# A change to a kernel

A Trainium2 kernel in raw Bass. Each change is traced through the code before it is run; then its result is given, and at the end why.

## The inputs

From the reference program:

~~~python
D_MODEL = 1024
BATCH = 1
SEQ = 4096
DEPTH = 1
CHUNK = 64
PLE_DIM = 256
GLA_HEADS = 4
GLA_DK = 64
GLA_DV = 128
GLA_WIDTH = GLA_HEADS * GLA_DV
GLA_QK = GLA_HEADS * GLA_DK
GATE_RANK = 16
GATE_TAU = 16.0
CONV_WIDTH = 512
CONV_K = 3
D_MIX = GLA_WIDTH + CONV_WIDTH
SPLITS = [GLA_QK, GLA_QK, GLA_WIDTH, GLA_WIDTH, GATE_RANK,
          CONV_WIDTH, CONV_WIDTH, CONV_WIDTH, CONV_WIDTH]
D_IN = int(sum(SPLITS))
EPS = 1e-6
kernel_name = "hybrid_gla_shortconv_block"
_drawn_inputs = setup_inputs
def setup_inputs(seed: int = 0) -> dict:
    key = jax.random.key(seed)
    ks = jax.random.split(key, 16)
    f32 = jnp.float32
    x = jax.random.normal(ks[0], (BATCH, SEQ, D_MODEL), f32)
    p = jax.random.normal(ks[1], (DEPTH, BATCH, SEQ, PLE_DIM), f32)
    norm_w = 1.0 + 0.02 * jax.random.normal(ks[2], (DEPTH, D_MODEL), f32)
    w_in = jax.random.normal(ks[3], (DEPTH, D_MODEL, D_IN), f32) * D_MODEL ** -0.5
    w_alpha_up = jax.random.normal(ks[4], (DEPTH, GATE_RANK, GLA_QK), f32) * GATE_RANK ** -0.5
    b_alpha = 0.5 + 0.1 * jax.random.normal(ks[5], (DEPTH, GLA_QK), f32)
    gla_norm_w = 1.0 + 0.02 * jax.random.normal(ks[6], (DEPTH, GLA_DV), f32)
    conv_w = jax.random.normal(ks[7], (DEPTH, CONV_K, CONV_WIDTH), f32) * CONV_K ** -0.5
    conv_b = 0.02 * jax.random.normal(ks[8], (DEPTH, CONV_WIDTH), f32)
    w_out = jax.random.normal(ks[9], (DEPTH, D_MIX, D_MODEL), f32) * D_MIX ** -0.5
    w_ple = jax.random.normal(ks[10], (DEPTH, PLE_DIM, D_MODEL), f32) * PLE_DIM ** -0.5
    w_ple_gate = jax.random.normal(ks[11], (DEPTH, D_MODEL, D_MODEL), f32) * D_MODEL ** -0.5
    b_ple_gate = 0.02 * jax.random.normal(ks[12], (DEPTH, D_MODEL), f32)
    final_norm_w = 1.0 + 0.02 * jax.random.normal(ks[13], (D_MODEL,), f32)
    return {"x": x, "p": p, "norm_w": norm_w, "w_in": w_in, "w_alpha_up": w_alpha_up,
            "b_alpha": b_alpha, "gla_norm_w": gla_norm_w, "conv_w": conv_w, "conv_b": conv_b,
            "w_out": w_out, "w_ple": w_ple, "w_ple_gate": w_ple_gate, "b_ple_gate": b_ple_gate,
            "final_norm_w": final_norm_w}
def setup_inputs(seed=0):
    import zlib
    import numpy as np
    out = dict(_drawn_inputs(seed))
    spreads = {}
    factors = {'norm_w': 2.899,
     'b_alpha': 3.218,
     'gla_norm_w': 178.832,
     'conv_b': 67.267,
     'b_ple_gate': 200.0,
     'final_norm_w': 20.592,
     'w_ple_gate': 30.256,
     'p': 7.363,
     'w_ple': 7.373}
    for name, (base, spread) in spreads.items():
        noise = np.random.default_rng([zlib.crc32(name.encode()), seed]).standard_normal(out[name].shape)
        drawn = base * np.exp(spread * noise) if base else spread * noise
        out[name] = __import__('jax').numpy.asarray(drawn.astype(out[name].dtype))
    for name, factor in factors.items():
        out[name] = (out[name] * factor).astype(out[name].dtype)
    return out
~~~

## The kernel

This version passes the check below. Parts that the changes do not touch are left out, as marked.

~~~python
from contextlib import ExitStack
import concourse.bass as bass
from concourse import mybir
P = 128
D_MODEL, SEQ = 1024, 4096
TB = 512
NB = SEQ // TB
KT = D_MODEL // P
HEADS, DK, DV = 4, 64, 128
QK, RANK, CHUNK = HEADS * DK, 16, 64
KA = QK + RANK
TT = TB // P
NCH = TB // CHUNK
PLE_K = 2
UP = 96
# ... lines 16 to 18 left out
HALF_A, HALF_B = slice(0, TB // 2), slice(TB // 2, TB)
BIG = D_MODEL * 4
ROW = TB * 4
# ... lines 22 to 26 left out
LOG_EXP = "natural_log_exp_and_others"
V_NORM, V_GLA, V_CW, V_CB, V_BG, V_FIN = 0, 8, 9, 21, 25, 33
N_VEC = 41
# ... lines 30 to 32 left out
P1, P6, P7, P2, P5, P3, P4 = range(7)
NP = NB // 2
STEPS = 3 * NP
CONV_STEPS = 2 * NP
Q11, Q12, Q21, Q22 = range(4)
OPERAND = (Q11, Q11, Q12, Q21, Q11, Q22, Q21)
A_BANK = (2, 0, 1, 5)
C_BANK = (6, 3, 4, 7)
CC, CU, GC, CB = range(4)
HT = TB // 2
# ... lines 43 to 48 stand in the diff
MAIN = (0, 1, 2)
O_BANK = (3, 4)
DS_BANK = (5, 6)
SMALL = 7
STAT = 5
H_SCALED, H_DONE = 1, 2
TILES = {GLA: 14}
# ... lines 56 to 62 stand in the diff
          out, y_scratch, h_scratch, n_scratch, w_scratch, g_scratch):
    with ExitStack() as ctx:
        def sb(name, shape, dt=F32):
            return ctx.enter_context(nc.sbuf_tensor(name, shape, dt))
        def sem(name):
# ... lines 68 to 70 left out
        ps = [ctx.enter_context(nc.psum_tensor(f"bank{i}", [P, 512], F32)) for i in range(8)]
# ... lines 72 to 74 left out
        XH = sb("XH", [P, KT, TB], F32R)
        xl_at = (nc.sbuf_base + 31) // 32 * 32
        XL = sb("XL", [P, KT, TB], F32R)
        XHg = over("XHg", [P, 2, 4, HT], xh_at, F32R)
        XLg = over("XLg", [P, 2, 4, HT], xl_at, F32R)
        WPH = over("WPH", [P, PLE_K, KT, P], xh_at + 4 * ROW, F32R)
        WPL = over("WPL", [P, PLE_K, KT, P], xl_at + 4 * ROW, F32R)
        at = (nc.sbuf_base + 31) // 32 * 32
        sb("region", [P, 78080 // 4])
        vec = sb("vec", [P, N_VEC])
        eps = sb("eps", [P, 1])
        mask_at = (nc.sbuf_base + 31) // 32 * 32
        mask = sb("mask", [P, P + 2])
        ones = sb("ones", [P, P], F32R)
# ... lines 89 to 91 left out
        WC = over("WC", [P, 7, 4, 2, 4, P], w_at, F32R)
        VH = over("VH", [P, 4, KT, P], w_at, F32R)
        VL = over("VL", [P, 4, KT, P], w_at + 4 * BIG, F32R)
        KAH = over("KAH", [P, KT, KA], w_at + 8 * BIG, F32R)
        KAL = over("KAL", [P, KT, KA], w_at + 8 * BIG + KT * KA * 4, F32R)
        qg_at = w_at + 8 * BIG + 2 * KT * KA * 4
        QG = over("QG", [P, 6, 2, KT, P], qg_at, F32R)
        L = over("L", [P, TT, QK], qg_at + 12 * BIG)
        v_sb = over("v_sb", [P, TT, HEADS * DV], qg_at + 13 * BIG)
        bias = over("bias", [P, QK], qg_at + 15 * BIG)
# ... lines 102 to 106 left out
        raws = (raw, raw_odd)
# ... lines 108 to 156 left out
        acc = over("acc", [P, 2, TB], at + 29 * ROW)
        total = over("total", [P, TB], at + 31 * ROW)
        total_lo = over("total_lo", [P, TB], at + 31 * ROW, F32R)
        total_hi = over("total_hi", [P, TB], at + 32 * ROW, F32R)
        R_out = over("R_out", [P, TB], at + 33 * ROW)
        p_raw = over("p_raw", [P, PLE_K, TB], at + 34 * ROW)
        PL = over("PL", [P, PLE_K, TB], at + 34 * ROW, F32R)
# ... lines 164 to 179 left out
        first_sq, first_sum, first_mean, first_root = (sem(f"first_{i}") for i in ("sq", "sum", "mean", "root"))
# ... lines 181 to 226 left out
        prep_stored = [sem(f"prep_stored{i}") for i in range(6)]
# ... lines 228 to 247 left out
        rows_stored = [sem(f"rows_stored{i}") for i in range(8)]
# ... lines 249 to 252 left out
        gx_lo = sem("gx_lo")
        g_prod = sem("g_prod")
        g_copied = sem("g_copied")
        g_sum = sem("g_sum")
# ... lines 257 to 260 left out
        g_sq = sem("g_sq")
        g_acc = sem("g_acc")
        g_t1, g_t2, g_t3, g_t4 = (sem(f"g_t{i}") for i in (1, 2, 3, 4))
        out_sum = sem("out_sum")
        out_sum_hi = sem("out_sum_hi")
        out_split = sem("out_split")
        out_mean = sem("out_mean")
        out_root = sem("out_root")
        out_rstd = sem("out_rstd")
        out_norm = sem("out_norm")
# ... lines 271 to 323 left out
        h_count = 16 * NB * KT // 8
# ... lines 325 to 340 left out
        def square_place(b, u):
            if u in FIRST_SQUARE:
                return acc[:, RESULT[u // 2][0]]
            return osq[:, ADDED.index(u) % 2]
        def wait_prepared(eng, phases):
            for i in range(6):
                if phases < 4:
                    eng.wait_ge(prep_stored[i], 16 * 4 * phases * PREP_STORES[i])
                else:
                    eng.wait_ge(prep_stored[i], 16 * 4 * (3 * PREP_STORES[i] + LATE_STORES[i]))
        block = ctx.enter_context(nc.Block())
        @block.sync
        def _(sp):
# ... lines 354 to 359 left out
            def store_heads(b):
                for h in range(HEADS):
                    sp.wait_ge(head_step, 2 * (4 * b + h) + H_DONE)
                    tokens = slice(h % 2 * TB // 2, (h % 2 + 1) * TB // 2)
                    sp.dma_start(y_scratch[b, :, h // 2 * 2:h // 2 * 2 + 2, tokens],
# ... lines 365 to 374 left out
            def load_weights(ph, i):
                sp.dma_start(WC[:, i].bitcast(F32), w_scratch[ph, i].rearrange("p (q h k c) -> p q h k c", q=4, h=2, k=4)
                             ).then_inc(w_chunk[i], 16)
            def first_weights():
# ... lines 379 to 384 left out
                load_weights(0, P2)
                wait_tile(sp, GLA, NB - 1, 11)
                load_weights(0, P5)
                wait_tile(sp, GLA, NB - 1, 13)
                load_weights(0, P3)
                sp.wait_ge(ds_done, NCH * NB)
                sp.wait_ge(gm_done, NB)
                load_weights(0, P4)
            def next_weights(g, i):
                if g % NP < NP - 1:
# ... lines 395 to 403 stand in the diff
                sp.dma_start(y_scratch[2 * (g % NP) + t, :, 4 + 2 * (g // NP) + jj], y_sb[:, n % 2]).then_inc(
                    y_stored[n % 2], 16)
            def conv(g):
                if g > 0:
                    store_y(g - 1, 2, 1, 0)
# ... lines 409 to 412 left out
                next_weights(g, P2)
                store_y(g, 0, 0, 0)
                next_weights(g, P5)
                next_weights(g, P3)
                store_y(g, 1, 0, 1)
                next_weights(g, P4)
# ... lines 419 to 425 left out
            def store_h(n):
                b, m = tile_of(n)
                sp.wait_ge(c_out, c_count(CONV_STEPS) + n + 1)
                sp.dma_start(h_scratch[b, :, m], xt[:, n % 8]).then_inc(rows_stored[n % 8], 16)
                if n + 6 < 16 * NP:
                    if n >= 2:
                        sp.wait_ge(rows_stored[(n + 6) % 8], 16 * ((n + 6) // 8))
                    load_xt(n + 6)
            def out_proj(g):
# ... lines 435 to 440 left out
                if g == STEPS - 1:
# ... lines 442 to 449 left out
                if g == STEPS - 1:
                    sp.wait_ge(sx_lo, 2 * (7 * g + P5 + 1))
                    for c in range(8):
                        sp.wait_ge(rows_stored[c], 16 * 2 * (NP - 1))
# ... lines 454 to 467 left out
            def store_out(b, odd):
                for c in range(4):
                    sp.wait_ge(out_norm, 8 * b + 2 * c + 2)
                    sp.dma_start(out[b, :, 2 * c:2 * c + 2], raws[odd][:, 2 * c:2 * c + 2]).then_inc(
                        rows_stored[c], 16)
            def gate(b):
                if b == 0:
                    for c in range(8):
                        sp.wait_ge(rows_stored[c], h_count)
                else:
                    store_out(b - 1, (b - 1) % 2)
                if b < NB - 1:
                    if b > 0:
                        for c in range(4):
                            sp.wait_ge(rows_stored[c], h_count + 16 * b)
                    load_raw(raws[(b + 1) % 2], h_scratch[b + 1], NB + b + 1)
# ... lines 484 to 494 left out
            sp.dma_start(vec[:], vectors).then_inc(consts_loaded, 16)
            sp.dma_start(mask[:], masks[:, 0:P + 2]).then_inc(consts_loaded, 16)
            sp.dma_start(ident[:], masks[:, P + 2:]).then_inc(consts_loaded, 16)
            sp.dma_start(bias[:], b_alpha).then_inc(consts_loaded, 16)
# ... lines 499 to 507 left out
            first_weights()
            store_heads(NB - 1)
            for g in range(CONV_STEPS):
                conv(g)
            for g in range(CONV_STEPS, STEPS):
# ... lines 513 to 521 stand in the diff
            pool.memset(eps[:], EPS).then_inc(memsets, 1)
            pool.memset(hist[:, NCH - 1], 0.0).then_inc(memsets, 1)
            for pair in range(2):
                pool.memset(q_diag[pair][:], 0.0).then_inc(memsets, 1)
            pool.memset(wup_raw[:], 0.0).then_inc(memsets, 1)
# ... lines 527 to 537 left out
            for n in range(N_W):
# ... lines 539 to 556 left out
                elif n < W_Q:
                    hi, lo = VH[:, n - W_V], VL[:, n - W_V]
                    src = source_tile.rearrange("p (k c) -> p k c", k=KT)
# ... lines 560 to 566 left out
                else:
                    pool.tensor_scalar(hi, src, 1.0, 0.0, ALU.mult, ALU.add).then_inc(w_hi, 1)
# ... lines 569 to 576 left out
            def split(n, ph, q, made, i, j, hi_before):
                buf, hi = buffers_of(ph)
                if hi_before > 0:
                    pool.wait_ge(prep_stored[5], 16 * hi_before)
                pool.tensor_scalar(hi[:], buf[:, j], 1.0, 0.0, ALU.mult, ALU.add).then_inc(prep_done, 1)
                pool.wait_ge(prep_done, 18 * n + made + 1)
                part = slice(2 * q * TB, 2 * q * TB + TB)
                pool.dma_start(w_scratch[ph, i, :, part], hi[:].bitcast(F32)).then_inc(prep_stored[5], 16)
# ... lines 585 to 587 left out
                pool.dma_start(w_scratch[ph, i, :, part], buf[:, j]).then_inc(prep_stored[j], 16)
            def prep_load(ph, q):
# ... lines 590 to 592 left out
                if n > 0:
                    pool.wait_ge(prep_stored[0], 16 * n)
                    pool.wait_ge(prep_stored[1], 16 * n)
                    pool.wait_ge(prep_stored[2], 16 * 2 * n)
                    pool.wait_ge(prep_stored[3], 16 * 2 * n)
# ... lines 598 to 601 left out
            def prep_part(ph, q, i):
                n = 4 * ph + q
                if i == 0:
                    pool.wait_ge(prep_loaded[0], 16 * (n + 1))
                    pool.wait_ge(prep_loaded[1], 16 * (n + 1))
                    if n > 0:
                        pool.wait_ge(prep_stored[4], 16 * n)
# ... lines 609 to 613 left out
                elif i == 2:
                    pool.wait_ge(prep_stored[2], 16 * (2 * n + 1))
# ... lines 616 to 619 left out
                elif i == 4:
                    pool.wait_ge(prep_stored[3], 16 * (2 * n + 1))
# ... lines 622 to 627 left out
            def late_load(q):
# ... lines 629 to 633 left out
                else:
                    pool.wait_ge(prep_stored[2], 16 * (24 + 2 * q))
                    pool.wait_ge(prep_stored[3], 16 * (24 + q))
                pool.dma_start(PB_late[:, 0:2], first.rearrange("p (h c) -> p h c", h=2)).then_inc(prep_loaded[0], 16)
                pool.dma_start(PB_late[:, 2:4], second.rearrange("p (h c) -> p h c", h=2)).then_inc(prep_loaded[1], 16)
            def late_part(q, i):
                made = 12 * q
                if i == 0:
                    pool.wait_ge(prep_loaded[0], 16 * (12 + q + 1))
                    pool.wait_ge(prep_loaded[1], 16 * (12 + q + 1))
                    if q > 0:
                        pool.wait_ge(prep_stored[4], 16 * (12 + q))
# ... lines 646 to 648 left out
                elif i == 1:
                    pool.wait_ge(prep_stored[2], 16 * (24 + 2 * q + 1))
# ... lines 651 to 664 left out
            def piece(n, src, raw_buf, hi_buf, hi_dst, lo_dst):
# ... lines 666 to 669 left out
                pool.tensor_scalar(hi_buf, raw_buf, 1.0, 0.0, ALU.mult, ALU.add).then_inc(tile_split, 1)
# ... lines 671 to 684 left out
            def prep_tile(m):
                if m == 0:
                    wait_prepared(pool, 4)
                columns = slice(m * D_MODEL, (m + 1) * D_MODEL)
# ... lines 689 to 700 left out
            def load_quadrant(g, quadrant):
                half, t = quadrant // 2, quadrant % 2
                b = 2 * (g % NP) + t
# ... lines 704 to 709 left out
            def difference(g, a, b, made):
                for h in range(2):
                    k = slice(2 * h, 2 * h + 2)
# ... lines 713 to 720 left out
            load_quadrant(0, Q21)
            for g in range(STEPS):
                s = 7 * g
                pool.wait_ge(rq_loaded[Q12], 16 * (g + 1))
# ... lines 725 to 735 stand in the diff
                pool.wait_ge(t4_made, 2 * (g + 1))
                difference(g, Q11, Q11, t1_made)
                if g == STEPS - 1:
                    continue
                if g == CONV_STEPS - 1:
                    for c in range(2):
                        pool.wait_ge(y_stored[c], y_count(NP + 1))
# ... lines 743 to 747 left out
                split_waits(s + P5)
                load_quadrant(g + 1, Q11)
                if g in GATE_SLOTS:
                    gate_parts(g, 1)
                split_waits(s + P3)
                pool.wait_ge(t1_made, 2 * (g + 1))
                load_quadrant(g + 1, Q22)
                if g in GATE_SLOTS:
                    gate_parts(g, 2)
                split_waits(s + P4)
                load_quadrant(g + 1, Q21)
        @block.tensor
        def _(pe):
            def big_tile(phase, b, i, acc_ap, products, after=None, waits=None):
# ... lines 762 to 765 left out
                for k in range(KT):
# ... lines 767 to 781 left out
                    mm = nc.tensor.matmul(acc_ap, hl[0], hl[1], start=False, stop=(k == KT - 1))
                    if last:
                        mm.then_inc(x_free, 1)
                    elif k == KT - 1:
                        mm.then_inc(tile_done[phase], 1)
# ... lines 787 to 818 left out
            def v_tile(b, t, after=None):
# ... lines 820 to 823 left out
                bank = main_bank(b, v_place(b, t))[:, :].rearrange("p (s c) -> p s c", s=4)
# ... lines 825 to 830 left out
            def pair_out(b, pair, c):
# ... lines 832 to 836 left out
                bank = ps[O_BANK[half]][:].rearrange("p (h c t) -> p h c t", h=2, c=NCH // 2)
                mm = nc.tensor.matmul(bank[:, :, c % (NCH // 2)], hist[:, c, pair], q_diag[pair][:, c],
                                      start=True, stop=True)
                if c % (NCH // 2) == NCH // 2 - 1:
                    mm.then_inc(o_done, 1)
# ... lines 842 to 855 left out
            def turn_a(b):
# ... lines 857 to 861 left out
                for t in range(TT):
                    mm = nc.tensor.transpose(ps[SMALL][0:UP, t * P:t * P + P], a_rep[:, t], ident[:])
                mm.then_inc(aT_done, 1)
            def logits(b, i):
                for t in range(2 * i, 2 * i + 2):
                    mm = nc.tensor.matmul(ps[SMALL][:, (t % 2) * QK:(t % 2) * QK + QK],
                                          aT[:, t * P:t * P + P], wup[:], start=True, stop=True)
                mm.then_inc(z_done, 1)
# ... lines 870 to 873 left out
            def chunk_sums(b):
                for f in range(2):
                    for t in range(TT):
                        mm = nc.tensor.matmul(ps[SMALL][:, f * NCH + 2 * t:f * NCH + 2 * t + 2],
                                              L[:, t, f * P:f * P + P], member, start=True, stop=True)
                mm.then_inc(gm_done, 1)
            def increments(b, group):
                for h in range(HEADS):
                    for ch in range(GROUP * group, GROUP * group + GROUP):
                        rows = slice(CHUNK * (ch % 2), CHUNK * (ch % 2) + CHUNK)
                        mm = nc.tensor.matmul(
# ... lines 885 to 887 left out
                        if h == HEADS - 1:
                            mm.then_inc(ds_done, 1)
# ... lines 890 to 967 left out
            def stage_of(g, i, hook):
                s = 7 * g + i
                for q in range(4):
                    if g % NP == 0 and q == 0:
                        pe.wait_ge(w_chunk[i], 16 * (g // NP + 1))
                    bank = ps[(A_BANK if i in (P1, P6, P7, P4) else C_BANK)[q]]
                    wait_bank(g, i, q)
                    for k in range(4):
                        if q == 0 and k % 2 == 0:
                            pe.wait_ge(sx_hi, 2 * s + k // 2 + 1)
                        xh, xl = XH[:, slot(s) + k], XL[:, slot(s) + k]
                        nc.tensor.matmul(bank[:], WC[:, i, q, 0, k], xh, start=(k == 0 and i in (P1, P2, P5)),
                                         stop=False, skip_group_check=True)
                        nc.tensor.matmul(bank[:], WC[:, i, q, 1, k], xh, start=False, stop=False,
                                         skip_group_check=True)
                        if q == 0 and k % 2 == 0:
                            pe.wait_ge(sx_lo, 2 * s + k // 2 + 1)
                        mm = nc.tensor.matmul(bank[:], WC[:, i, q, 0, k], xl, start=False, stop=(k == 3),
                                              skip_group_check=True)
                        if q == 3:
                            mm.then_inc(sx_free, 1)
                        elif k == 3:
                            mm.then_inc(product_done, 1)
                        if hook is not None:
                            hook(16 * i + 4 * q + k)
            def wait_bank(g, i, q):
# ... lines 994 to 1016 left out
                elif i == P2:
                    pe.wait_ge(c_out, c12(g - 1, q))
                elif i == P5:
                    pe.wait_ge(c_out, c11(g, q))
                elif i == P3:
# ... lines 1022 to 1038 left out
            def wait_out_read(bank):
                if bank in A_BANK:
                    pe.wait_ge(c_out, c21(STEPS - 1, A_BANK.index(bank)))
                else:
                    pe.wait_ge(c_out, c12(STEPS - 1, C_BANK.index(bank)))
            def gate_product(b, i):
                z = 7 * b + i
                banks = GATE_A if i in (P1, P6, P7, P4) else GATE_C
                for q in range(4):
                    if b == 0 and q == 0:
                        pe.wait_ge(w_chunk[i], 16 * 4)
                    if q % 2 == 0:
                        wait_gate_bank(b, i, q // 2)
                    if q == 0:
# ... lines 1053 to 1067 stand in the diff
                    wait_out_read((GATE_A if i == P1 else GATE_C)[pair])
                elif i == P1:
                    pe.wait_ge(g_sig, 8 * (b - 1) + 7 + pair)
                elif i == P2:
                    pe.wait_ge(g_sum, 6 * (b - 1) + 5 + pair)
# ... lines 1073 to 1076 left out
                elif i == P5:
                    pe.wait_ge(g_sum, 6 * b + 1 + pair)
                elif i == P3:
                    pe.wait_ge(g_sum, 6 * b + 3 + pair)
                else:
                    pe.wait_ge(g_copied, 6 * b + 5 + pair)
            def ple_unit(b, u):
                n = 8 * b + u
                if n == 0:
                    pe.wait_ge(wp_loaded, 32)
                if u == 0:
                    pe.wait_ge(p_hi, b + 1)
                    pe.wait_ge(p_lo, b + 1)
                if n < 3:
                    wait_out_read(PLE_BANK[n])
                else:
                    pe.wait_ge(g_scaled, n - 2)
                t, half = RESULT[u // 2]
                tokens = slice(t * HT, t * HT + HT)
                for j in range(2):
                    m = 4 * half + 2 * (u % 2) + j
                    acc_ap = ps[PLE_BANK[n % 3]][:, j * HT:j * HT + HT]
                    for k in range(PLE_K):
                        nc.tensor.matmul(acc_ap, WPH[:, k, m], PH[:, k, tokens], start=(k == 0), stop=False)
                        nc.tensor.matmul(acc_ap, WPL[:, k, m], PH[:, k, tokens], start=False, stop=False)
                        mm = nc.tensor.matmul(acc_ap, WPH[:, k, m], PL[:, k, tokens], start=False,
                                              stop=(k == PLE_K - 1))
                mm.then_inc(ple_done, 1)
            def gate(b):
                gate_product(b, P1)
                gate_product(b, P6)
# ... lines 1108 to 1127 stand in the diff
            first_mean_of(HALF_A).then_inc(first_mean, 1)
            pe.wait_ge(suffix_ready, 1)
            over_blocks(pe, gla, apart=2)
            for g in range(STEPS):
# ... lines 1132 to 1138 stand in the diff
                for k in range(KT):
                    act.wait_ge(n_ready, 8 * step + k + 1)
                    if not (isinstance(step, int) and step == 0):
                        act.wait_ge(x_free, 8 * (step - 1) + k + 1)
                    nc.scalar.activation(XH[:, k], src[:, k], ACT.Copy).then_inc(x_hi, 1)
# ... lines 1144 to 1154 left out
            def x_rms(s):
                act.wait_ge(x_mean, s + 1)
                nc.scalar.activation(R[:], ps[SMALL][:], ACT.Ln, bias=eps[:], scale=1.0 / D_MODEL).then_inc(
                    x_root, 1)
                act.wait_ge(x_root, s + 1)
                nc.scalar.activation(R[:], R[:], ACT.Exp, scale=-0.5).then_inc(x_rstd, 1)
# ... lines 1161 to 1165 left out
            def first_rms(half, mean, root, rstd):
                act.wait_ge(mean, 1)
                nc.scalar.activation(R[:, half], ps[SMALL][:, half], ACT.Ln, bias=eps[:], scale=1.0 / D_MODEL
                                     ).then_inc(root, 1)
                act.wait_ge(root, 1)
                nc.scalar.activation(R[:, half], R[:, half], ACT.Exp, scale=-0.5).then_inc(rstd, 1)
            def evacuate(b, i, dst, src, func=ACT.Copy, scale=1.0):
                wait_tile(act, GLA, b, i)
                nc.scalar.activation(dst, src, func, scale=scale).then_inc(evacuated, 1)
            def ka_out(b, t):
# ... lines 1176 to 1179 left out
                bank = ps[MAIN[ka_place(b, t) % 3]]
# ... lines 1181 to 1188 left out
            def q_out(b, t):
# ... lines 1190 to 1192 left out
                for odd in range(2):
                    rows = slice(DK * odd, DK * odd + DK)
                    mm = nc.scalar.activation(
                        q_diag[t][rows, :, odd], ps[MAIN[(8 + t) % 3]][rows, :].rearrange("p (c t) -> p c t", c=NCH),
                        ACT.Copy, scale=DK ** -0.5)
                mm.then_inc(evacuated, 1)
# ... lines 1199 to 1208 left out
            def head_rms(b, h):
# ... lines 1210 to 1212 left out
                nc.scalar.activation(rt[:], ps[SMALL][:], ACT.Ln, bias=eps[:], scale=1.0 / DV).then_inc(
                    head_root, 1)
                act.wait_ge(head_root, 4 * b + h + 1)
                nc.scalar.activation(rt[:], rt[:], ACT.Exp, scale=-0.5).then_inc(head_rstd, 1)
# ... lines 1217 to 1221 left out
            def log_sigmoid(b):
                act.wait_ge(z_neg, b + 1)
                nc.scalar.activation(tmp[:], tmp[:], ACT.Exp).then_inc(z_exp, 1)
            def log_sigmoid_ln(b):
                act.wait_ge(z_exp, b + 1)
                nc.scalar.activation(tmp[:], tmp[:], ACT.Ln, bias=1.0).then_inc(z_log, 1)
            def decay_out(b, i):
                act.wait_ge(cum_done, 2 * b + i + 1)
                nc.scalar.activation(tmp[:, i], ps[SMALL][:], ACT.Exp).then_inc(decay, 1)
            def gamma_out(b):
# ... lines 1232 to 1234 left out
                nc.scalar.activation(gamma[:].rearrange("p f c -> p (f c)"), ps[SMALL][:, 0:2 * NCH],
                                     ACT.Exp).then_inc(gamma_ready, 1)
# ... lines 1237 to 1332 left out
            def last_low(g):
                wait_product(act, 7 * g + P4, CC)
                act.wait_ge(u_made, 3 * (g + 1))
                nc.scalar.activation(ccs[:], ps[A_BANK[CC]][:], ACT.Copy).then_inc(low_out, 1)
                wait_product(act, 7 * g + P4, GC)
# ... lines 1338 to 1390 left out
            def gate_hi(z):
# ... lines 1392 to 1405 left out
                if z < 2:
                    act.wait_ge(sx_free, 4 * (7 * STEPS - 1))
                else:
                    act.wait_ge(g_prod, 4 * (z - 1))
                nc.scalar.activation(XHg[:, z % 2], gate_operand(z), ACT.Copy).then_inc(gx_hi, 1)
            def gate_copy(b, i, pair):
                act.wait_ge(g_prod, 4 * (7 * b + i) + 2 * pair + 2)
                if i == P7:
                    act.wait_ge(g_sum, 6 * b + 1 + pair)
                elif b == 0:
                    act.wait_ge(xt_e, 12 * NP)
                elif i == P1:
                    act.wait_ge(g_sum, 6 * (b - 1) + 3 + pair)
                else:
                    act.wait_ge(g_sum, 6 * (b - 1) + 5 + pair)
                nc.scalar.activation((EBg if i == P6 else EAg)[:, pair], ps[GATE_A[pair]][:], ACT.Copy).then_inc(
                    g_copied, 1)
            def sigmoid(b, u):
                n = 8 * b + u
                tile = gt[:, n % 3]
                if u < 6:
                    act.wait_ge(g_sum, 6 * b + u + 1)
                    src = tile
                else:
                    act.wait_ge(g_prod, 4 * (7 * b + P4) + 2 * (u - 6) + 2)
                    act.wait_ge(g_mixed, n - 2)
                    src = ps[GATE_A[u - 6]][:]
                half = RESULT[u // 2][1]
                for j in range(2):
                    m = 4 * half + 2 * (u % 2) + j
                    mm = nc.scalar.activation(two(tile)[:, j], two(src)[:, j], ACT.Sigmoid,
                                              bias=vec[:, V_BG + m:V_BG + m + 1])
                mm.then_inc(g_sig, 1)
            def gate_square(b, u):
                act.wait_ge(g_mixed, 8 * b + u + 1)
                if u in FIRST_SQUARE:
                    if b > 0:
                        act.wait_ge(out_sum, b)
                else:
                    n = 6 * b + ADDED.index(u)
                    if n >= 2:
                        act.wait_ge(g_acc, n - 1)
                nc.scalar.activation(two(square_place(b, u)), unit_view(raws[b % 2], u), ACT.Square).then_inc(g_sq, 1)
            def gate(b):
# ... lines 1450 to 1456 left out
                gate_hi(z + P2)
                split_p_hi(b)
                if b > 0:
                    nc.scalar.preload_act_table_set(LOG_EXP)
                    out_rms(b - 1)
                gate_hi(z + P5)
                sigmoid(b, 0)
                gate_copy(b, P7, 0)
                sigmoid(b, 1)
                gate_copy(b, P7, 1)
                gate_hi(z + P3)
                gate_square(b, 0)
                gate_square(b, 1)
                sigmoid(b, 2)
                sigmoid(b, 3)
                gate_hi(z + P4)
                gate_square(b, 2)
# ... lines 1474 to 1488 stand in the diff
                    out_root, 1)
                act.wait_ge(out_root, b + 1)
                nc.scalar.activation(R_out[:], R_out[:], ACT.Exp, scale=-0.5).then_inc(out_rstd, 1)
            def value_hi(tiles):
                for i in tiles:
                    act.wait_ge(early_loaded[2 + i], 16)
                    nc.scalar.activation(VH[:, i], early_v[i].rearrange("p (k c) -> p k c", k=KT), ACT.Copy).then_inc(
                        v_hi, 1)
            act.wait_ge(memsets, 5)
            nc.scalar.preload_act_table_set(LOG_EXP)
            first_square(HALF_A, first_loaded, range(KT), first_sq)
# ... lines 1500 to 1507 left out
            for k in range(KT):
# ... lines 1509 to 1513 left out
            for k in range(KT):
# ... lines 1515 to 1517 left out
            act.wait_ge(up_loaded, 48)
            nc.scalar.activation(wup[:], wup_raw[:], ACT.Copy).then_inc(up_hi, 1)
            over_blocks(act, gla, apart=2)
            for g in range(STEPS):
                step(g)
            for b in range(NB):
                gate(b)
            out_rms(NB - 1)
        @block.vector
        def _(dve):
            def split_lo(step, src, ks=range(KT)):
                for k in ks:
                    dve.wait_ge(x_hi, 8 * step + k + 1)
                    nc.vector.tensor_tensor(XL[:, k], src[:, k], XH[:, k].bitcast(F32), ALU.subtract).then_inc(
                        x_lo, 1)
# ... lines 1533 to 1542 left out
            def normalise(step, ks):
                for k in ks:
                    if k % 2 == 0:
                        dve.wait_ge(raw_loaded[k // 2], 16 * (step + 1))
                    nc.vector.scalar_tensor_tensor(out=raw[:, k], in0=raw[:, k],
                                                   scalar=vec[:, V_NORM + k:V_NORM + k + 1], in1=R[:],
                                                   op0=ALU.mult, op1=ALU.mult).then_inc(n_ready, 1)
# ... lines 1550 to 1553 left out
            def head(b, h):
                n = 4 * b + h
                pair, half = h // 2, h % 2
                tokens = slice(half * TB // 2, (half + 1) * TB // 2)
# ... lines 1558 to 1561 left out
                nc.vector.scalar_tensor_tensor(out=y_sb[:, h % 2], in0=ps[O_BANK[h % 2]][:],
                                               scalar=vec[:, V_GLA:V_GLA + 1], in1=rt[:],
                                               op0=ALU.mult, op1=ALU.mult).then_inc(head_step, 1)
                dve.wait_ge(head_step, 2 * n + H_SCALED)
                dve.wait_ge(evacuated, 14 * b + 12 + 2 * pair)
                nc.vector.tensor_tensor(flat, flat, sg[:, 2 * pair:2 * pair + 2, tokens], ALU.mult).then_inc(
# ... lines 1568 to 1573 left out
            def add_bias(b, i):
# ... lines 1575 to 1577 left out
                nc.vector.tensor_tensor(L[:, 2 * i:2 * i + 2], ps[SMALL][:].rearrange("p (t c) -> p t c", t=2),
                                        bias[:].unsqueeze(1).broadcast_to([P, 2, QK]), ALU.add).then_inc(z_ready, 1)
            def minus_abs(b):
# ... lines 1581 to 1584 left out
                nc.vector.scalar_tensor_tensor(out=tmp[:].rearrange("p i c -> p (i c)"), in0=z, scalar=-1.0,
                                               in1=z, op0=ALU.mult, op1=ALU.min).then_inc(z_neg, 1)
# ... lines 1587 to 1601 left out
            def decay_k(b, i):
                dve.wait_ge(decay, 2 * b + i + 1)
                k = ka_sb[:, 2 * i:2 * i + 2, 0:QK]
                nc.vector.tensor_tensor(k, k, tmp[:, i].rearrange("p (t c) -> p t c", t=2), ALU.mult).then_inc(
                    kdec, 1)
            def state(b, ch):
# ... lines 1608 to 1614 left out
                for f in range(2):
                    nc.vector.scalar_tensor_tensor(out=hist[:, ch, f], in0=hist[:, (ch - 1) % NCH, f],
                                                   scalar=gamma[:, f, ch:ch + 1],
                                                   in1=ps[DS_BANK[ch % 2]][:, ds_cols(ch, f)],
                                                   op0=ALU.mult, op1=ALU.add).then_inc(s_updated, 1)
# ... lines 1620 to 1685 left out
            def make_t4(g):
                for h in range(2):
                    k = slice(2 * h, 2 * h + 2)
                    dve.wait_ge(t2_made, 2 * g + h + 1)
                    dve.wait_ge(sx_lo, 2 * (7 * g + P2) + h + 1)
# ... lines 1691 to 1696 left out
            def product_of(g, n, count, jj, t):
                dve.wait_ge(c_out, count)
                nc.vector.tensor_tensor(u[:, jj, 2 + t * TB:2 + t * TB + TB], ccs[:], cus[:], ALU.mult).then_inc(
# ... lines 1700 to 1735 left out
            def low_gate(g):
                wait_product(dve, 7 * g + P4, CB)
                nc.vector.tensor_tensor(cv[:], cv[:], ps[A_BANK[CB]][:], ALU.mult).then_inc(c_out, 1)
# ... lines 1739 to 1803 left out
            def add_products(g, c, i, qs=range(4)):
                for q in qs:
# ... lines 1806 to 1811 left out
                    bank = (A_BANK if c == 3 else C_BANK)[q]
                    nc.vector.tensor_tensor(xt[:, n % 8], xt[:, n % 8], ps[bank][:], ALU.add).then_inc(c_out, 1)
# ... lines 1814 to 1846 left out
            def gate_t3(b):
# ... lines 1848 to 1852 left out
                if b == 0:
                    dve.wait_ge(xt_e, 12 * (NP - 1) + 8)
                else:
                    dve.wait_ge(gx_lo, 7 * (b - 1) + P5 + 1)
                nc.vector.tensor_tensor(TA[:], quadrant(src, Q22), quadrant(src, Q12), ALU.subtract).then_inc(g_t3, 1)
            def gate_t2(b):
# ... lines 1859 to 1861 left out
                if b > 0:
                    dve.wait_ge(gx_lo, 7 * (b - 1) + P4 + 1)
                nc.vector.tensor_tensor(TB_[:], TA[:], quadrant(raws[b % 2], Q11), ALU.add).then_inc(g_t2, 1)
            def gate_t1_t4(b):
                src = raws[b % 2]
                dve.wait_ge(gx_lo, 7 * b + P7 + 1)
# ... lines 1868 to 1870 left out
            def gate_lo(z):
# ... lines 1872 to 1874 left out
                nc.vector.tensor_tensor(XLg[:, z % 2], gate_operand(z), XHg[:, z % 2].bitcast(F32),
                                        ALU.subtract).then_inc(gx_lo, 1)
            def gate_sum(b, u):
                n, pair = 8 * b + u, u % 2
                if n == 0:
                    for c in range(8):
                        dve.wait_ge(rows_stored[c], h_count)
                if n >= 3:
                    dve.wait_ge(g_mixed, n - 2)
                dve.wait_ge(g_prod, 4 * (7 * b + (P2, P5, P3)[u // 2]) + 2 * pair + 2)
                other = EBg if u >= 4 else EAg
                dve.wait_ge(g_copied, 6 * b + (1, 5, 3)[u // 2] + pair)
                nc.vector.tensor_tensor(gt[:, n % 3], ps[GATE_C[pair]][:], other[:, pair], ALU.add).then_inc(g_sum, 1)
            def gate_mix(b, u):
# ... lines 1889 to 1891 left out
                nc.vector.tensor_tensor(gt[:, n % 3], gt[:, n % 3], ps[PLE_BANK[n % 3]][:], ALU.mult).then_inc(
                    g_scaled, 1)
                dve.wait_ge(g_scaled, n + 1)
                here = unit_view(raws[b % 2], u)
                nc.vector.tensor_tensor(here, here, two(gt[:, n % 3]), ALU.add).then_inc(g_mixed, 1)
            def add_square(b, u):
                n = 6 * b + ADDED.index(u)
                dve.wait_ge(g_sq, 8 * b + u + 1)
                if n > 0:
                    dve.wait_ge(g_acc, n)
                here = acc[:, RESULT[u // 2][0]]
                nc.vector.tensor_tensor(here, here, square_place(b, u), ALU.add).then_inc(g_acc, 1)
            def gate_total(b):
                dve.wait_ge(g_acc, 6 * (b + 1))
                if b > 0:
                    dve.wait_ge(out_mean, b)
# ... lines 1908 to 1915 stand in the diff
                nc.vector.tensor_tensor(total_lo[:], total[:], total_hi[:].bitcast(F32), ALU.subtract).then_inc(
                    out_split, 1)
            def gate(b):
                z = 7 * b
                gate_lo(z + P6)
                gate_lo(z + P7)
                gate_t1_t4(b)
                gate_lo(z + P2)
                split_p_lo(b)
                if b > 0:
                    dve.wait_ge(out_rstd, b)
                    final_norm(b - 1, range(4))
                gate_lo(z + P5)
                if b > 0:
                    final_norm(b - 1, range(4, 8))
                gate_sum(b, 0)
                gate_sum(b, 1)
                gate_lo(z + P3)
# ... lines 1934 to 1938 left out
                gate_lo(z + P4)
# ... lines 1940 to 1945 left out
                gate_lo(z + 7)
                gate_mix(b, 4)
                gate_mix(b, 5)
                gate_t2(b + 1)
                add_square(b, 4)
# ... lines 1951 to 1959 stand in the diff
                                                   scalar=vec[:, V_FIN + m:V_FIN + m + 1], in1=R_out[:],
                                                   op0=ALU.mult, op1=ALU.mult).then_inc(out_norm, 1)
            def first_sums(half, k, squared, summed):
                dve.wait_ge(squared, k + 1)
                if k > 1:
# ... lines 1965 to 1967 left out
            def first_normalise(half, k, done):
                nc.vector.scalar_tensor_tensor(out=raw[:, k, half], in0=raw[:, k, half],
                                               scalar=vec[:, V_NORM + k:V_NORM + k + 1], in1=R[:, half],
                                               op0=ALU.mult, op1=ALU.mult).then_inc(done, 1)
# ... lines 1972 to 1976 left out
            for k in range(1, KT):
# ... lines 1978 to 1980 left out
            for k in range(KT + FIRST_AHEAD):
                if k < KT:
# ... lines 1983 to 1985 left out
                if 1 <= k < KT:
                    first_sums(HALF_B, k, x_sq, x_sum)
            dve.wait_ge(x_rstd, 1)
            for k in range(KT + FIRST_AHEAD):
                if k < KT:
# ... lines 1991 to 1993 left out
            for i in range(4 - V_BY_DVE, 4):
                dve.wait_ge(v_hi, i + 1)
                nc.vector.tensor_tensor(VL[:, i], early_v[i].rearrange("p (k c) -> p k c", k=KT),
                                        VH[:, i].bitcast(F32), ALU.subtract).then_inc(v_lo, 1)
            dve.wait_ge(up_hi, 1)
            rows = slice(64, 64 + RANK)
# ... lines 2000 to 2002 left out
            make_t2(0)
            for g in range(CONV_STEPS):
                conv(g)
            for g in range(CONV_STEPS, STEPS):
# ... lines 2007 to 2014 stand in the diff
    import concourse.bacc as bacc
    from concourse.bass_utils import run_bass_kernel_spmd
    def blocks(a):
        return np.ascontiguousarray(np.asarray(a).reshape(NB, TB, -1, P).transpose(0, 3, 2, 1))
# ... lines 2019 to 2026 left out
    ka = np.concatenate([k, a], axis=1).reshape(KT, P, KA).transpose(1, 0, 2)
    conv = np.stack([m.reshape(D_MODEL, 4, P) for m in (cc, cu, gc, cb)], axis=2).reshape(D_MODEL, 4 * 512)
    ple = np.asarray(w_ple)[0].reshape(PLE_K, P, D_MODEL)
# ... lines 2030 to 2049 left out
    args.append(nc.dram_tensor("out_dram", (NB, P, KT, TB), F32, kind="ExternalOutput").ap())
    args.append(nc.dram_tensor("y_scratch", (NB, P, KT, TB), F32).ap())
    args.append(nc.dram_tensor("h_scratch", (NB, P, KT, TB), F32).ap())
# ... lines 2053 to 2059 left out
~~~

## The check

Each version is built for the chip and then run in the instruction-level simulator with its race detector on. The run must end, and the outputs must be finite and agree with the reference within bounds. A version can fail by a data race, a semaphore race, a deadlock, NaN or inf, wrong values, a read of memory that it has not written, or a refusal by the build. The simulator fills memory that was never written with NaN and refuses most reads of bytes that still belong to an earlier tile.

## Change 1, to the kernel above

~~~diff
--- before.py
+++ after.py
@@ -43,6 +43,7 @@
 GATE_A = (3, 4)
 GATE_C = (0, 1)
 PLE_BANK = (6, 7, 2)
+LAST_STAT = (0, 5)
 RESULT = ((0, 0), (1, 1), (1, 0), (0, 1))
 FIRST_SQUARE = (0, 2)
 ADDED = (1, 3, 4, 5, 6, 7)
@@ -56,7 +57,8 @@
 PREP_STORES = (1, 1, 2, 2, 1, 7)
 PLAIN = ((P1, 0, 0), (P2, 0, 1), (P4, 1, 1))
 STRIPS = 4 * 2 * len(PLAIN)
-GATE_SLOTS = {NB: (1, 1, 1), NB + 1: (5, 3, 1), NB + 2: (5, 2, 1)}
+STRIPS_OF = (0, 4, 4, 4, 3, 3, 3, 3)
+GATE_SLOTS = {NB: (1, 1, 1), NB + 1: (5, 3, 0), NB + 2: (5, 1, 1), NB + 3: (2,)}
 LATE_STORES = (0, 0, 2, 1, 1, 4)
 C_W0, C_W1, C_W2, C_GATED = range(1, 5)
 def build(nc, xb, pb, w_ka, w_in, w_out, w_gate, w_ple, w_up, b_alpha, vectors, masks,
@@ -395,9 +397,14 @@
                     return
                 sp.wait_ge(sx_free, 4 * (7 * g + i + 1))
                 if i == P1:
-                    wait_prepared(sp, g // NP + 2)
-                    if g == STEPS - 1:
+                    if g < STEPS - 1:
+                        wait_prepared(sp, g // NP + 2)
+                    else:
                         sp.wait_ge(tile_stored, 16 * 2 * STRIPS)
+                        sp.wait_ge(prep_stored[2], 16 * (24 + 8))
+                        sp.wait_ge(prep_stored[5], 16 * (84 + 14))
+                if i == P5 and g == STEPS - 1:
+                    wait_prepared(sp, 4)
                 load_weights(g // NP + 1, i)
             def store_y(g, n, jj, t):
                 sp.wait_ge(conv_step, conv_done(g, n))
@@ -513,9 +520,14 @@
                 out_proj(g)
             for b in range(NB):
                 gate(b)
-            store_out(NB - 1, 1)
+            for n, t in enumerate((1, 0)):
+                tokens = slice(t * HT, t * HT + HT)
+                for c in range(4):
+                    m = slice(2 * c, 2 * c + 2)
+                    sp.wait_ge(out_norm, 8 * (NB - 1 + n) + 2 * c + 2)
+                    sp.dma_start(out[NB - 1, :, m, tokens], raws[(NB - 1) % 2][:, m, tokens]).then_inc(rows_stored[c], 16)
             for c in range(4):
-                sp.wait_ge(rows_stored[c], h_count + 16 * NB)
+                sp.wait_ge(rows_stored[c], h_count + 16 * (NB + 1))
         @block.gpsimd
         def _(pool):
             pool.memset(ones[:].bitcast(F32), 1.0).then_inc(memsets, 1)
@@ -725,11 +737,11 @@
                 pool.wait_ge(rq_loaded[Q22], 16 * (g + 1))
                 difference(g, Q12, Q12, t3_made)
                 if is_conv(g):
-                    for n in range(3 * g, 3 * g + 3):
+                    for n in range(sum(STRIPS_OF[:g]), sum(STRIPS_OF[:g + 1])):
                         strip(n)
-                elif g in GATE_SLOTS:
+                else:
                     gate_parts(g, 0)
-                elif g == STEPS - 1:
+                if g == STEPS - 1:
                     for n in range(PLE_K):
                         prep_tile(n)
                 split_waits(s + P6)
@@ -1053,15 +1065,19 @@
                         pe.wait_ge(gx_hi, z + 1)
                     acc_ap = ps[banks[q // 2]][:, q % 2 * HT:q % 2 * HT + HT]
                     for k in range(4):
-                        xh, xl = XHg[:, z % 2, k], XLg[:, z % 2, k]
+                        xh = XHg[:, z % 2, k]
                         nc.tensor.matmul(acc_ap, WC[:, i, q, 0, k], xh, start=(k == 0 and q % 2 == 0 and i in (P1, P2, P5)),
                                          stop=False, skip_group_check=True)
                         nc.tensor.matmul(acc_ap, WC[:, i, q, 1, k], xh, start=False, stop=False,
                                          skip_group_check=True)
-                        if q == 0 and k == 0:
-                            pe.wait_ge(gx_lo, z + 1)
-                        mm = nc.tensor.matmul(acc_ap, WC[:, i, q, 0, k], xl, start=False, stop=(k == 3),
-                                              skip_group_check=True)
+                        if q > 0:
+                            mm = nc.tensor.matmul(acc_ap, WC[:, i, q, 0, k], XLg[:, z % 2, k], start=False, stop=(k == 3),
+                                                  skip_group_check=True)
+                    if q == 0:
+                        pe.wait_ge(gx_lo, z + 1)
+                        for k in range(4):
+                            mm = nc.tensor.matmul(acc_ap, WC[:, i, q, 0, k], XLg[:, z % 2, k], start=False, stop=(k == 3),
+                                                  skip_group_check=True)
                     mm.then_inc(g_prod, 1)
             def wait_gate_bank(b, i, pair):
                 if i in (P1, P2) and b == 0:
@@ -1108,20 +1124,37 @@
                 if b > 0:
                     out_stats(b - 1)
                 gate_product(b, P7)
-                for c, i in enumerate((P2, P5, P3, P4)):
+                for c, i in enumerate((P2, P5, P3)):
                     gate_product(b, i)
                     ple_unit(b, 2 * c)
                     ple_unit(b, 2 * c + 1)
+                if b < NB - 1:
+                    gate_product(b, P4)
+                ple_unit(b, 6)
+                ple_unit(b, 7)
+                if b == NB - 1:
+                    gate_product(b, P4)
             def out_stats(b):
                 if b == 0:
                     wait_out_read(STAT)
-                if b == NB - 1:
-                    pe.wait_ge(out_sum, NB)
-                    nc.tensor.matmul(ps[STAT][:], ones[:].bitcast(F32), total[:], start=True, stop=True).then_inc(
-                        out_mean, 1)
-                    return
                 pe.wait_ge(out_split, b + 1)
                 mean_of_split(STAT, total_hi[:], total_lo[:]).then_inc(out_mean, 1)
+            def last_stats():
+                b = NB - 1
+                def product(t, squares, start, stop):
+                    bank = ps[LAST_STAT[t]][:, t * HT:t * HT + HT]
+                    for j in range(2):
+                        mm = nc.tensor.matmul(bank, ones[:].bitcast(F32), squares[:, j * HT:j * HT + HT],
+                                              start=(start and j == 0), stop=(stop and j == 1))
+                    return mm
+                pe.wait_ge(g_acc, 6 * b + 4)
+                product(1, acc[:, 1], True, True).then_inc(out_mean, 1)
+                pe.wait_ge(g_sum, 6 * b + 5)
+                product(0, acc[:, 0], True, False)
+                pe.wait_ge(g_sq, 8 * b + 7)
+                product(0, square_place(b, 6), False, False)
+                pe.wait_ge(g_sq, 8 * b + 8)
+                product(0, square_place(b, 7), False, True).then_inc(out_mean, 1)
             pe.wait_ge(memsets, 5)
             pe.wait_ge(consts_loaded, 64)
             pe.wait_ge(first_sum, 7)
@@ -1132,7 +1165,7 @@
                 step(g)
             for b in range(NB):
                 gate(b)
-            out_stats(NB - 1)
+            last_stats()
         @block.scalar
         def _(act):
             def split_hi(step, src):
@@ -1474,15 +1507,31 @@
                 gate_square(b, 3)
                 sigmoid(b, 4)
                 sigmoid(b, 5)
+                if b == NB - 1:
+                    gate_square(b, 4)
+                    gate_square(b, 5)
+                    sigmoid(b, 6)
+                    gate_square(b, 6)
+                    sigmoid(b, 7)
+                    nc.scalar.preload_act_table_set(LOG_EXP)
+                    last_rms(1, NB)
+                    gate_square(b, 7)
+                    last_rms(0, NB + 1)
+                    return
                 gate_hi(z + 7)
                 sigmoid(b, 6)
                 gate_square(b, 4)
                 sigmoid(b, 7)
-                if b == NB - 1:
-                    nc.scalar.preload_act_table_set(LOG_EXP)
                 gate_square(b, 5)
                 gate_square(b, 6)
                 gate_square(b, 7)
+            def last_rms(t, n):
+                tokens = slice(t * HT, t * HT + HT)
+                act.wait_ge(out_mean, n)
+                nc.scalar.activation(R_out[:, tokens], ps[LAST_STAT[t]][:, tokens], ACT.Ln, bias=eps[:],
+                                     scale=1.0 / D_MODEL).then_inc(out_root, 1)
+                act.wait_ge(out_root, n)
+                nc.scalar.activation(R_out[:, tokens], R_out[:, tokens], ACT.Exp, scale=-0.5).then_inc(out_rstd, 1)
             def out_rms(b):
                 act.wait_ge(out_mean, b + 1)
                 nc.scalar.activation(R_out[:], ps[STAT][:], ACT.Ln, bias=eps[:], scale=1.0 / D_MODEL).then_inc(
@@ -1908,8 +1957,6 @@
                 halves = acc[:].rearrange("p t (j c) -> p t j c", j=2)
                 nc.vector.tensor_tensor(total[:].rearrange("p (t c) -> p t c", t=2), halves[:, :, 0], halves[:, :, 1],
                                         ALU.add).then_inc(out_sum, 1)
-                if b == NB - 1:
-                    return
                 dve.wait_ge(out_sum, b + 1)
                 nc.vector.tensor_copy(total_hi[:], total[:]).then_inc(out_sum_hi, 1)
                 dve.wait_ge(out_sum_hi, b + 1)
@@ -1951,9 +1998,17 @@
                 add_square(b, 5)
                 gate_mix(b, 6)
                 gate_mix(b, 7)
+                if b == NB - 1:
+                    return
                 add_square(b, 6)
                 add_square(b, 7)
                 gate_total(b)
+            def last_norm(t):
+                tokens = slice(t * HT, t * HT + HT)
+                for m in range(KT):
+                    here = raws[(NB - 1) % 2][:, m, tokens]
+                    nc.vector.scalar_tensor_tensor(out=here, in0=here, scalar=vec[:, V_FIN + m:V_FIN + m + 1],
+                                                   in1=R_out[:, tokens], op0=ALU.mult, op1=ALU.mult).then_inc(out_norm, 1)
             def final_norm(b, tiles):
                 for m in tiles:
                     nc.vector.scalar_tensor_tensor(out=raws[b % 2][:, m], in0=raws[b % 2][:, m],
@@ -2007,8 +2062,9 @@
                 out_proj(g)
             for b in range(NB):
                 gate(b)
-            dve.wait_ge(out_rstd, NB)
-            final_norm(NB - 1, range(KT))
+            for n, t in enumerate((1, 0)):
+                dve.wait_ge(out_rstd, NB + n)
+                last_norm(t)
 def kernel(x, p, norm_w, w_in, w_alpha_up, b_alpha, gla_norm_w, conv_w, conv_b,
            w_out, w_ple, w_ple_gate, b_ple_gate, final_norm_w):
     import numpy as np
~~~

### Trace

1. Hunks in order.
 - Constants: `LAST_STAT = (0, 5)`, `STRIPS_OF`, a new `GATE_SLOTS` with key `NB + 3`.
 - SP `next_weights`: at g = STEPS-1 the P1 load waits on `prep_stored[2]`, `prep_stored[5]`; the full wait moves to P5.
 - SP end: the last store splits into two token halves on `out_norm`; final `rows_stored` target is `h_count + 16 * (NB + 1)`.
 - Pool: strips follow `STRIPS_OF`; `gate_parts(g, 0)` runs for every g past the conv steps.
 - PE `gate_product`: low-part products of q = 0 move behind the high ones.
 - PE `gate`: in the last block P4 follows `ple_unit` 6 and 7; `last_stats` replaces the last `out_stats`, using banks 0 and 5, `out_mean`.
 - ACT `gate`: a last-block branch with `last_rms`, on `R_out`, `out_root`, `out_rstd`.
 - DVE: `gate_total` loses its early return; `gate` returns early for the last block; `last_norm` replaces the last `final_norm`.

2. Strip and slot counts. NB = 8, NP = 4, STEPS = 12, CONV_STEPS = 8. `STRIPS` is 4·2·3 = 24, and `STRIPS_OF` sums to 0+4+4+4+3+3+3+3 = 24, so strips 0..23 run once each. `GATE_SLOTS` held 3+9+8 = 20 and now holds 3+8+7+2 = 20, over g = 8, 9, 10, 11. For g = 11 the tuple has one entry, and `if g == STEPS - 1: continue` comes before `gate_parts(g, 1)`, so index 1 is never asked for. The body of `gate_parts` is left out.

3. P1 load at g = 11. `LATE_STORES` gives index 2 eight late stores in all, so `16 * (24 + 8)` is its full count; index 5 has 84 + 16, and the wait asks for 84 + 14. Does some load before P5 need the last two stores? Which phases `late_part` writes last is in left-out lines, so no fault can be drawn from this.

4. `gate_product` reordering. For q = 0 the eight high products run with k = 0 first carrying `start`, then `gx_lo` is waited for, then four low products, the last with stop. `mm` is the last low product, so `g_prod` rises once per q after the group. For q > 0 the low part follows in the k loop, behind the wait already made. Every product still appears once.

5. Could the last block deadlock with P4 after `ple_unit`? b = 7: `ple_unit(7, 6)` has n = 62 and waits `g_scaled` 60, made by `gate_mix(7, 3)`; unit 7 waits 61, made by `gate_mix(7, 4)`, which rests on P3's products and sigmoid 4. Neither depends on P4. P4 then serves `sigmoid(b, 6)`. ACT runs squares 4 and 5 first, which need `g_mixed` 61 and 62; DVE makes those mixes before `gate_mix(b, 6)`. `gate_square(b, 6)` needs `g_mixed` 63, behind sigmoid 6. No cycle in the printed lines.

6. The squares in `last_stats`. RESULT puts u = 0, 1, 6, 7 at token half 0 and u = 2..5 at half 1. Thus `acc[:, 1]` is finished after the additions of 3, 4 and 5, and `g_acc` 6·7+4 = 46 covers 1, 3, 4, 5. `acc[:, 0]` then holds u = 0 and 1. The remaining u = 6 and 7 come straight from `square_place`, `osq` slots 0 and 1, after `g_sq` 63 and 64. Slot reuse: u = 6 is n = 46 and waits `g_acc` 45, u = 4's addition; u = 7 waits 46, u = 5's. The sums agree with `gate_total`.

7. Banks in `last_stats`. Bank 0 is `GATE_C[0]`; its last reader is `gate_sum(7, 4)`, whose increment brings `g_sum` to 47 = 6·7+5, the value waited for. Bank 5 was last read by `out_rms(6)`, whose Ln ACT finished waiting for before it made squares 4 and 5, so `g_acc` 46 orders it. A `start` clears bits over the whole bank, as the Trainium skill's PSUM page states, but each of these banks holds only one group at that time. The bank-0 group keeps `start` to its first product.

8. Semaphore values. `out_stats` for b = 0..6 gives `out_mean` 7; `last_stats` adds two, 8 for half 1 and 9 for half 0. `last_rms(1, 8)` and `last_rms(0, 9)` match, with `out_root` and `out_rstd` reaching 8 and then 9. DVE waits `out_rstd` 8 before `last_norm(1)` and 9 before `last_norm(0)`. `out_norm` starts at 56; the SP asks 58..64, then 66..72. `rows_stored` gets 7 + 2 = 9 stores per c, which is NB + 1. These close.

9. Which calls follow `gate` on ACT? PE's trailing `out_stats(NB - 1)` became `last_stats()`, and DVE's `final_norm(NB - 1, ...)` became `last_norm`. The ACT queue printed in the kernel ends with `for b in range(NB): gate(b)` and then `out_rms(NB - 1)`. No hunk touches that line: the ACT hunk shifts the offset from 33 to 49 and the next hunk, `-1908 +1957`, still has offset 49. So `out_rms(7)` remains after `last_rms`.

10. Run that remaining call. `act.wait_ge(out_mean, b + 1)` asks for 8, already passed by 9. Then the Ln activation writes all of `R_out[:]` from `ps[STAT][:]`, raising `out_root` to 10. `act.wait_ge(out_root, b + 1)` asks for 8, already met by `last_rms(1, NB)`, so it does not hold for this Ln. The Exp then reads and rewrites `R_out[:]` in place.

11. Does anything hold these writes back until DVE has read `R_out`? `last_norm(1)` reads `R_out[:, HT:]` in eight instructions after `out_rstd` 8; `last_norm(0)` reads `R_out[:, :HT]` in eight after 9. The increment to 9 is made by the Exp directly before the stray Ln on ACT. Between them ACT waits only on `out_mean`, already met. No wait on `out_norm` exists in `out_rms`. The stray write of 512 columns and DVE's reads are therefore unordered, in both halves. Formerly `out_rms(NB - 1)` was the sole producer and DVE read afterwards.

12. The values also differ: bank 5 columns 0..255 still hold block 6's means, since `last_stats` writes only columns 256..511 there. The Ln result and a wrong half-0 scale can thus reach `last_norm(0)`. The stale means were written by `out_stats(6)`, so the read is of written memory. The Ln to Exp pair with no effective wait is a second unordered read after write, on one engine; the skill's PSUM page says the ScalarE queue is strict FIFO, which is issue order and not a finished write.

13. Ranking. The stray `out_rms(NB - 1)` rewriting `R_out` while `last_norm` reads it exists on every schedule, since no semaphore joins the two. Wrong values could result, but the race detector meets the unordered accesses first. Waits are all met, so no hang is expected. The forecast is a data race on `R_out`.

Verdict before the run: it fails with a data race (chance of passing: 4 in 100).

### Result

The version failed with a data race.

~~~text
RaceCondition: Single-core race (core 0)
WRITE(R_out_117) without proper synchronization with prior op READ(R_out_117) which is DVE instruction #1566, but this WRITE is only synchronized with DVE instructions through #1558.
Prior Instruction I-18966 : DVE TensorScalarPtr out=[dt.float32@raw_odd_67_set+3840:[[4096, 128], [1, 256]]] in=[dt.float32@raw_odd_67_set+3840:[[4096, 128], [1, 256]], dt.float32@vec_set+40:[[41, 128], [1, 1]], dt.float32@R_out_117_set+256:[[512, 128], [1, 256]]] op0=AluOpType.mult reverse0=False op1=AluOpType.mult reverse1=False apply_transpose=False is_tensor_scalar_addr=False is_scalar_tensor_tensor=True is_tensor_tensor_scan=False negate_second_output=False  update:S[out_norm]++1
Current Instruction I-15570 : ACT Activation wait:S[out_mean]>=8 out=[dt.float32@R_out_117_set:[[512, 128], [1, 512]]] in=[dt.float32@bank5_set:[[512, 128], [1, 512]], dt.float32@eps_set:[[1, 128], [1, 1]], 0.0009765625, 0] func=ActivationFunctionType.Ln  update:S[out_root]++1
~~~

## Trying a fix

Steps 9 to 11 found it. I-15570, the ACT Ln with `out_mean` >= 8 over all 512 columns, is the leftover `out_rms(NB - 1)`. I-18966, DVE #1566, is a `last_norm(1)` read of `R_out` from column 256. The leftover call must go.

~~~diff
--- before.py
+++ after.py
@@ -1572,5 +1572,4 @@
             for b in range(NB):
                 gate(b)
-            out_rms(NB - 1)
         @block.vector
         def _(dve):
~~~

After the removal, ACT writes `R_out` for the last block only in `last_rms`, each half before its `out_rstd` count 8 or 9, and nothing rewrites it afterwards. `out_mean` 8 and 9 have their own waits, and no printed wait needs `out_root` above 9. The remaining risk is a second fault behind the first: the late weight loads with `prep_stored[5]` at 98, or the split final stores. The printed counts close. Chance of passing: 87 in 100.

The patched version passed the check.

The run confirms that deleting the leftover call ends the race; the patched version was not run on a chip. The patch cures the fault at its source, and all other lines of the change stay. It adds no wait and gives up no overlap, and no other printed place needs mending. The new store halves and weight waits passed together with the rest, so no run tested a hunk alone.

## Why change 1 failed

The deciding rule: a write must be ordered after the earlier reads of the bytes that it replaces. The waits of the leftover `out_rms(NB - 1)` ask for counts that are reached without any of the `last_norm` reads, so they give no such order. Before the change the same call made the value that DVE waited for, so `out_rstd` protected it. A chip would be exposed too: the Trainium skill's big-picture page says engines run in parallel and synchronize only through semaphores. The effect there was not run.

The trace in hindsight. The forecast of the data race was right, and steps 9 to 11 decided it. Step 4 overstates one point: k = 0 of q = 0 carries `start` only for `i in (P1, P2, P5)`; the other four phases accumulate, as before the change. The counts recomputed (24 strips, 20 slots, `g_acc` 46, `g_sum` 47, `out_root` 10) hold.

Step 12's further faults, the Ln to Exp pair and the stale half of bank 5, leave with the deleted call, so the patched version has neither. Step 3 rested on left-out lines, and so did parts of step 2; the pass settles those doubts, and step 5's, for the simulator only.

To carry over. When a final call is replaced by a new path on several engines, check that its old counterpart is gone from every queue; a leftover call whose semaphore thresholds are already met can rewrite its buffer unordered with the new readers.
